# A change to a kernel

A Trainium2 kernel in raw Bass. Each change is traced through the code before it is run; then its result is given, and at the end why.

## The inputs

From the reference program:

~~~python
D_MODEL = 1024
BATCH = 1
SEQ = 1024
DEPTH = 2
HEAD_DIM = 64
ROPE_THETA = 10000.0
RMS_EPS = 1e-6
MIX_HALF = D_MODEL // 2
A_HEADS = MIX_HALF // HEAD_DIM
A_KV_HEADS = 2
IDX_HEADS = 8
IDX_DIM = 64
DSA_TOPK = 256
Q_BLOCK = 128
B_HEAD_DIM = 128
B_HEADS = MIX_HALF // B_HEAD_DIM
B_CHUNK = 64
C_WIDTH = MIX_HALF
C_BLOCKS = 8
C_BLOCK_W = C_WIDTH // C_BLOCKS
CONV_WIDTH = 4
RG_C = 8.0
D_HEADS = MIX_HALF // HEAD_DIM
D_KV_HEADS = 2
WINDOW = 128
MLP_HIDDEN = 4 * D_MODEL
N_EVEN = (DEPTH + 1) // 2
N_ODD = DEPTH // 2
EVEN_SPLITS = (A_HEADS * HEAD_DIM, A_KV_HEADS * HEAD_DIM, A_KV_HEADS * HEAD_DIM,
               IDX_HEADS * IDX_DIM, IDX_DIM, IDX_HEADS,
               MIX_HALF, MIX_HALF, MIX_HALF, MIX_HALF)
ODD_SPLITS = (C_WIDTH, C_WIDTH, D_HEADS * HEAD_DIM, D_KV_HEADS * HEAD_DIM, D_KV_HEADS * HEAD_DIM)
kernel_name = 'hybrid_dsa_hgrn2_rglru_swa_trunk'
~~~

The reference program's inputs, by name, type and shape:

~~~text
x: float32 [1, 1024, 1024]
positions: int32 [1, 1024]
norm_mix_g: float32 [2, 1024]
norm_mlp_g: float32 [2, 1024]
even_w_in: float32 [1, 1024, 3400]
even_w_out: float32 [1, 1024, 1024]
a_q_norm_g: float32 [1, 64]
a_k_norm_g: float32 [1, 64]
b_lb_logits: float32 [2, 512]
b_out_norm_g: float32 [1, 128]
odd_w_in: float32 [1, 1024, 1792]
odd_w_out: float32 [1, 1024, 1024]
c_conv_w: float32 [1, 4, 512]
c_conv_b: float32 [1, 512]
c_rgate_w: float32 [1, 8, 64, 64]
c_rgate_b: float32 [1, 512]
c_igate_w: float32 [1, 8, 64, 64]
c_igate_b: float32 [1, 512]
c_lambda: float32 [1, 512]
d_q_norm_g: float32 [1, 64]
d_k_norm_g: float32 [1, 64]
d_sinks: float32 [1, 8]
mlp_w_up: float32 [2, 1024, 4096]
mlp_w_down: float32 [2, 4096, 1024]
~~~

## The kernel

This version passes the check below. Parts that the changes do not touch are left out, as marked.

~~~python
from contextlib import ExitStack
import math
import numpy as np
import concourse.bass as bass
from concourse import mybir
ALU = mybir.AluOpType
ACT = mybir.ActivationFunctionType
AX_X = mybir.AxisListType.X
F32 = mybir.dt.float32
F32R = mybir.dt.float32r
BF16 = mybir.dt.bfloat16
F16 = mybir.dt.float16
I32 = mybir.dt.int32
I8 = mybir.dt.int8
P = 128
S = 1024
D = 1024
T = S // P
KC = D // P
HT = S // 2
HID = 4 * D
HD = 64
NH = 8
# ... lines 24 to 27 left out
MLP_ITERS = HID // P // MLP_GROUP
# ... lines 29 to 32 left out
R_GMIX, R_GMLP, R_CONVB, R_RB, R_IB, R_LAM, R_CONVW, R_LB, R_GB, R_AQ, R_AK, R_DQ, R_DK = (
# ... lines 34 to 37 left out
        self.engine, self.semaphore, self.value = engine, semaphore, 0
# ... lines 39 to 45 left out
    def link(self, instruction):
        self.wait(self.mark(instruction))
def build(nc, a, inv_freq, out, stop=None):
    with ExitStack() as ctx:
        base = (nc.sbuf_base + 31) // 32 * 32
        KB = 1024
        def at(name, off, shape, dt=F32):
            return nc.alloc_sbuf_tensor_at(name, shape, dt, offset=base + off)
        def sem(name):
            return ctx.enter_context(nc.semaphore(name))
        R_H, R_WH, R_WL, R_RAW, R_X, R_U, R_C = 0, 64 * KB, 96 * KB, 128 * KB, 136 * KB, 168 * KB, 200 * KB
        M1, M2 = R_WH + 16 * KB, R_WL + 16 * KB
        h_hi = at("h_hi", R_H, [P, KC, S], F32R)
        h_lo = at("h_lo", R_H + 32 * KB, [P, KC, S], F32R)
# ... lines 60 to 71 left out
        ident, head_ones, rot = const("ident", 128), const("head_ones", 128), const("rot", 128)
        lmask = at("lmask", co[0], [P, 7, P], I8)
        cbias = const("cbias", 256)
        cT = const("cT", N_ROWS)
        sinkb = const("sinkb", 8)
        ss, sd, rstd = const("ss", 8), const("sd", 8), const("rstd", 8)
        epsc, onec = const("epsc", 1), const("onec", 1)
# ... lines 79 to 82 left out
        rq = const("rq", 64)
        negm, rows, mx = const("negm", 16), const("rows", 16), const("mx", 4)
        es, rs = const("es", 8), const("rs", 8)
# ... lines 86 to 94 left out
        kT = at("kT", R_X + 18 * KB, [P, S])
        va = at("va", R_X + 22 * KB, [P, T, P])
        ikT = at("ikT", R_X + 26 * KB, [P, S])
# ... lines 98 to 103 left out
        iw = small("iw", 64)
        tkc, tkb, cnt, kth, sfl, thr, need, keep = (
            small(n, 8, I32 if n == "keep" else F32) for n in ("tkc", "tkb", "cnt", "kth", "sfl", "thr", "need", "keep"))
        qT = at("qT", R_U, [P, 4, S])
        iqT = at("iqT", R_U + 16 * KB, [P, 4, S])
# ... lines 109 to 116 left out
        sq = at("sq", M2 + 4 * KB, [P, 2, HT])
# ... lines 118 to 125 stand in the diff
        bh = at("bh", R_H + 48 * KB, [P, 4, S])
# ... lines 127 to 133 left out
        oc = at("oc", R_U, [P, 4, S])
# ... lines 135 to 150 stand in the diff
        scr_g = nc.dram_tensor("scr_g", (P, 4, S), F32, kind="Internal").ap()
# ... lines 152 to 173 left out
        U_OUT1 = U_MIX1 + len(MIX1)
# ... lines 175 to 198 left out
        raw_landed = [sem("raw_landed0"), sem("raw_landed1")]
        w_hi_ready, w_ready = sem("w_hi_ready"), sem("w_ready")
        x_landed = [sem(f"x_landed{t}") for t in range(T)]
        own_act, own_dve, own_pool = sem("own_act"), sem("own_dve"), sem("own_pool")
# ... lines 203 to 221 stand in the diff
            "s_ready", "q_moved", "b_moved")}
# ... lines 223 to 236 left out
        H_MLP0 = 2 * len(MIX0)
        H_MIX1 = H_MLP0 + 2 * MLP_GROUP * MLP_ITERS
        H_MLP1 = H_MIX1 + 2 * len(MIX1)
# ... lines 240 to 246 stand in the diff
            return ROPE0.index((kind, j, hf)) if layer == 0 else len(ROPE0) + ROPE1.index((kind, j, hf))
# ... lines 248 to 250 left out
        def unit_used(n):
# ... lines 252 to 263 left out
            return (proj_done, H_MLP1 + 8 * i + 2 * j + 2) if j < 4 else (down_done, G_MLP1 + 16 * i + 16)
# ... lines 265 to 280 stand in the diff
                if n >= 2:
                    sp.wait_ge(w_ready, n - 1)
                dst = w_raw[:, n % 2, :].rearrange("p (k c) -> p k c", k=KC)
                for where, src in pieces:
                    d = dst[:, :, where] if where is not None else w_raw[:, n % 2, :]
                    sp.dma_start(d, src).then_inc(raw_landed[n % 2], 16)
# ... lines 287 to 343 left out
        def _(pool):
# ... lines 345 to 367 left out
            def split_unit(n, extra=None):
                split_high(n, extra)
                split_low(n)
# ... lines 371 to 389 left out
            for c, k0, v in ((0, 32, -1.0), (32, 0, 1.0), (64, 96, -1.0), (96, 64, 1.0)):
                own.link(g.affine_select(out=rot[:, c:c + 32], in_=rot[:, c:c + 32], compare_op=ALU.not_equal,
                                         fill=v, base=-k0, pattern=[[-1, 32]], channel_multiplier=1))
# ... lines 393 to 399 stand in the diff
                own.link(g.memset(lmask[:, l, :], 1.0))
# ... lines 401 to 432 left out
            for n in range(U_MIX1, U_OUT1 + 4):
                split_unit(n)
                if n == U_MIX1:
                    pool.wait_ge(n_turned, 48)
# ... lines 437 to 445 stand in the diff
                return x_landed[t], 16
            g0 = {1: G_OUT0, 2: G_MLP0 + 16 * (MLP_ITERS - 1), 3: G_OUT1}[phase]
            return x_added, g0 + 2 * t + 2
        GAIN = [R_GMIX, R_GMLP, R_GMIX + 8, R_GMLP + 8]
        XN = [[xn, xn2], [xn, xn2], [xn], [xn, xn2]]
        @block.scalar
        def _(act):
            own = Count(act, own_act)
# ... lines 454 to 502 left out
            def query_root(layer):
                act.wait_ge(sq_used, 10 * layer + 8)
                s.activation(rq[:], ps[:, 6, 0:64], ACT.Sqrt, scale=1.0 / HD, bias=epsc[:]).then_inc(sdq_ready, 1)
            def values_part(i, dst, p, buf):
                act.wait_ge(proj_done, p + 1)
# ... lines 508 to 544 stand in the diff
                        j, hf = divmod(p, 2)
                        act.wait_ge(proj_done, 8 * i + (h0 + p + 1))
                        act.wait_ge(down_done, 16 * i + (g0 - 16 + 8 * (hf + 1)))
# ... lines 548 to 554 left out
            for kind, j, _ in MIX0[:11]:
                for hf in range(2):
# ... lines 557 to 565 left out
                    if kind == "ik":
                        act.wait_ge(iw_turned, hf + 1)
                        s.activation(iw[:, 32 * hf:32 * hf + 32].rearrange("p (t c) -> p t c", t=4),
                                     ps[:, 6, :].rearrange("p (t c) -> p t c", t=4)[:, :, HD:HD + 8], ACT.Copy,
                                     scale=float(np.float32(HD ** -0.5) * np.float32(8 ** -0.5))) \
                            .then_inc(iw_ready, 1)
# ... lines 572 to 579 stand in the diff
                s.activation(rl[:, n % 2, 0:w], ps[:, 6 + n % 2, 0:w], ACT.Relu).then_inc(sc_read, 1)
            act.wait_ge(sc_added, len(SC_ITEMS))
            act.wait_ge(rope_done, len(ROPE0))
            act.wait_ge(cs_saved, 32)
            nb = 0
            for kind, j, _ in MIX0[11:]:
                for hf in range(2):
                    tk = slice(hf * HT, (hf + 1) * HT)
                    src = ps[:, p % 4, :]
# ... lines 589 to 620 left out
            for j in range(4):
                s.activation(bT[:, j, :], bT[:, j, :], ACT.Ln).then_inc(lf_ready, 1)
            act.wait_ge(lf_ready, 4)
            act.dma_start(bh[:], bT[:]).then_inc(hg["b_moved"], 16)
# ... lines 625 to 632 stand in the diff
                c, l = divmod(n, 7)
# ... lines 634 to 694 left out
            for kind, j, _ in MIX1:
                for hf in range(2):
# ... lines 697 to 724 left out
                                query_root(1)
# ... lines 726 to 732 stand in the diff
        def _(dve):
            own = Count(dve, own_dve)
# ... lines 735 to 743 left out
            def norm_low(phase, t):
                for b in range(2):
                    dve.wait_ge(n_hi, 16 * phase + 2 * t + b + 1)
                    for k in range(4):
                        kc = 4 * b + k
                        dst = slice(t * P, (t + 1) * P)
# ... lines 750 to 812 left out
            def rotate(layer, kind, j, hf):
# ... lines 814 to 822 left out
                if kind in ("ak", "dk"):
# ... lines 824 to 826 left out
                    dst = (kT if layer == 0 else dkT)[:, tk]
                    v.tensor_tensor(dst, t2[:, b, :], xn[:, HT:2 * HT], ALU.mult).then_inc(rope_done, 1)
                else:
                    dst = {"iq": iqT, "aq": qT, "dq": dqT}[kind][:, j, tk] if kind != "ik" else ikT[:, tk]
# ... lines 831 to 836 left out
            dve.wait_ge(proj_done, 1)
# ... lines 838 to 840 left out
            link(v.tensor_copy(score[:, 0:P], cbias[:, P:2 * P]))
# ... lines 842 to 848 stand in the diff
                if h == 0:
                    v.tensor_scalar(dst, rl[:, n % 2, 0:w], iw[:, 8 * q:8 * q + 1], None, ALU.mult) \
                        .then_inc(sc_added, 1)
                else:
                    dve.wait_ge(sc_added, n)
# ... lines 854 to 859 left out
            def block_of(q):
                return score[:, SCOFF[q]:SCOFF[q] + (q + 1) * P]
            NB = T - 2
# ... lines 863 to 899 left out
            for q in range(2, T):
# ... lines 901 to 911 left out
                link(v.scalar_tensor_tensor(out=blk, in0=blk, scalar=thr[:, i:i + 1], in1=eq,
                                            op0=ALU.is_gt, op1=ALU.add))
# ... lines 914 to 919 stand in the diff
                if i == 0:
# ... lines 921 to 998 stand in the diff
                    tk, B = slice(c * P, (c + 1) * P), 1 << l
                    if n >= RING:
                        cc, ll = divmod(n - RING, 7)
                        dve.wait_ge(hg["att"], 8 * cc + ll + 2)
# ... lines 1003 to 1006 left out
                    if l == L_KL_ARG:
                        if c:
                            dve.wait_ge(hg["kl_turned"], c)
                        last = bh[:, :, c * P + P - 1:c * P + P].to_broadcast((P, 4, P))
# ... lines 1011 to 1125 left out
            for j in range(4):
                dve.wait_ge(oc_hi, j + 1)
                v.tensor_tensor(h_lo[:, j, :], oc[:, j, :], h_hi[:, j, :].bitcast(F32), ALU.subtract) \
                    .then_inc(oc_lo, 1)
# ... lines 1130 to 1136 stand in the diff
                adds(16 * i, G_MLP1)
        @block.tensor
        def _(pe):
            t_ = nc.tensor
# ... lines 1141 to 1151 left out
            def products(out_, lhs, rhs, first, last):
                (ah, al), (bh, bl) = lhs, rhs
                t_.matmul(out_, ah, bh, start=first, stop=False)
                t_.matmul(out_, ah, bl, start=False, stop=False)
                return t_.matmul(out_, al, bh, start=False, stop=last)
# ... lines 1157 to 1233 left out
            def turn_values(i, p, buf, n_rope):
                pe.wait_ge(proj_free, p + 1)
                pe.wait_ge(rot_read, n_rope)
                if i:
                    pe.wait_ge(v_ready, i)
# ... lines 1239 to 1296 stand in the diff
            for t in range(T):
# ... lines 1298 to 1312 left out
            for n, (kind, j, _) in enumerate(MIX0):
# ... lines 1314 to 1318 left out
                    p += 1
# ... lines 1320 to 1326 stand in the diff
                        w = min(512, (q + 1) * P - bk * 512)
# ... lines 1328 to 1342 stand in the diff
                if c < T:
# ... lines 1344 to 1430 left out
            pe.wait_ge(v_ready, nv)
            pe.wait_ge(sdq_ready, 2)
# ... lines 1433 to 1441 stand in the diff
                up_group(8 * i, H_MLP1, U_MLP1, 1)
# ... lines 1443 to 1462 left out
~~~

## The check

Each version is built for the chip and then run in the instruction-level simulator with its race detector on. The run must end, and the outputs must be finite and agree with the reference within bounds. A version can fail by a data race, a semaphore race, a deadlock, NaN or inf, wrong values, a read of memory that it has not written, or a refusal by the build. The simulator fills memory that was never written with NaN and refuses most reads of bytes that still belong to an earlier tile.

## Change 1, to the kernel above

~~~diff
--- before.py
+++ after.py
@@ -118,8 +118,23 @@
         t2 = at("t2", M2 + 8 * KB, [P, 2, HT])
         cdump = at("cdump", R_C, [P, 2, 1024], BF16)
         pref = at("pref", R_C + 2 * KB, [P, 1024], F16)
-        Lb = at("Lb", M2, [P, 2, 1024])
-        PTb = at("PTb", M2 + 8 * KB, [P, 2, T, P])
+        iqH = at("iqH", M1 + 12 * KB, [P, 2, 4, P], F32R)
+        ikH = at("ikH", M2 + 8 * KB, [P, S], F32R)
+        iqL = at("iqL", R_U + 16 * KB, [P, 4, S], F32R)
+        ikL = at("ikL", R_X + 26 * KB, [P, S], F32R)
+        Lb = at("Lb", M2, [P, 4, 1024])
+        PTHb = at("PTHb", M1, [P, 3, 512], F32R)
+        PTLb = at("PTLb", M1 + 6 * KB, [P, 3, 512], F32R)
+        qH0 = at("qH0", M1 + 12 * KB, [P, 2, 4, P], F32R)
+        qL0 = at("qL0", R_U, [P, 4, S], F32R)
+        kH0 = at("kH0", R_C, [P, S], F32R)
+        kL0 = at("kL0", R_X + 18 * KB, [P, S], F32R)
+        vH0 = at("vH0", R_X + 26 * KB, [P, T, P], F32R)
+        vL0 = at("vL0", R_X + 22 * KB, [P, T, P], F32R)
+        VPAD = HD * 4
+        vH0w = at("vH0w", R_X + 26 * KB - VPAD, [P, S + P], F32R)
+        vL0w = at("vL0w", R_X + 22 * KB - VPAD, [P, S + P], F32R)
+        iwR = at("iwR", R_X + 30 * KB, [P, HD], F32R)
         vB = at("vB", R_X, [P, T, 512])
         sbg = at("sbg", R_X + 16 * KB, [P, 4, S])
         qh = at("qh", R_H + 16 * KB, [P, 4, S])
@@ -135,16 +150,24 @@
         dqT = at("dqT", R_U + 16 * KB, [P, 4, S])
         aa, th, ii, rc = (at(n, R_U + (16 + 4 * i) * KB, [P, S]) for i, n in enumerate(("aa", "th", "ii", "rc")))
         gel = at("gel", M1 + 8 * KB, [P, 2, S])
-        dkT = at("dkT", M1 + 12 * KB, [P, S])
-        dv = at("dv", M2 + 12 * KB, [P, T, P])
+        dkT = at("dkT", M2 + 12 * KB, [P, S])
+        dv = at("dv", M1 + 12 * KB, [P, T, P])
         xpad = at("xpad", M2, [P, S + 8])
         xc = at("xc", M2 + 4128, [P, S])
         rr = at("rr", M2 + 8256, [P, S])
         vtmp1 = at("vtmp1", M1 + 8 * KB, [P, HT])
-        Ld = at("Ld", R_U, [P, 2, 256])
-        PTd = at("PTd", R_U + 2 * KB, [P, 2, 2, P])
+        Ld = at("Ld", R_U, [P, 4, 256])
+        PTHd = at("PTHd", R_U + 4 * KB, [P, 2, 512], F32R)
+        PTLd = at("PTLd", R_U + 8 * KB, [P, 2, 512], F32R)
+        qH1 = at("qH1", R_U + 12 * KB, [P, 2, 4, P], F32R)
+        qL1 = at("qL1", R_U + 16 * KB, [P, 4, S], F32R)
+        kH1 = at("kH1", R_C, [P, S], F32R)
+        kL1 = at("kL1", M2 + 12 * KB, [P, S], F32R)
+        vH1 = at("vH1", M1 + 8 * KB, [P, T, P], F32R)
+        vL1 = at("vL1", M1 + 12 * KB, [P, T, P], F32R)
+        vH1w = at("vH1w", M1 + 8 * KB - VPAD, [P, S + P], F32R)
+        vL1w = at("vL1w", M1 + 12 * KB - VPAD, [P, S + P], F32R)
         gw = at("gw", R_C, [P, 8, P])
-        on = at("on", R_C, [P, 512])
         ub = at("ub", R_C, [P, 2, HT])
         ps = ctx.enter_context(nc.psum_tensor("ps", [P, 8, 512], F32))
         scr_v = nc.dram_tensor("scr_v", (P, T, 512), F32, kind="Internal").ap()
@@ -203,19 +226,20 @@
         (const_landed, cs_saved, cs_landed, consts_built, tables_arg, tables_ready, ct_turned, ct_ready, small_arg,
          small_exp, n_sd, n_xn, n_turned, n_hi, n_lo, proj_done, proj_free, down_done, x_added, u_hi_ready, u_squared, u_ready,
          rot_done, rot_read, rope_done, sq_used, sdq_ready, sdk_ready, rq_ready, iw_turned, iw_ready, ik_copied,
-         v_turned, v_ready, sc_done, sc_read, sc_added, score_ready, vb_saved, lf_ready, b_ready, hb_landed,
+         v_turned, v_ready, sc_done, sc_read, sc_added, topk_done, iw_rounded, vb_saved, lf_ready, b_ready, hb_landed,
          masks_ready, gw_zero, gw_landed, conv_done, gate_done, gate_read, a_ready, frac_ready, root_ready, oc_ready,
          oc_hi, oc_lo, out_saved) = (sem(n) for n in (
              "const_landed cs_saved cs_landed consts_built tables_arg tables_ready ct_turned ct_ready small_arg "
              "small_exp n_sd n_xn n_turned n_hi n_lo proj_done proj_free down_done x_added u_hi_ready u_squared u_ready "
              "rot_done rot_read rope_done sq_used sdq_ready sdk_ready rq_ready iw_turned iw_ready ik_copied "
-             "v_turned v_ready sc_done sc_read sc_added score_ready vb_saved lf_ready b_ready hb_landed "
+             "v_turned v_ready sc_done sc_read sc_added topk_done iw_rounded vb_saved lf_ready b_ready hb_landed "
              "masks_ready gw_zero gw_landed conv_done gate_done gate_read a_ready frac_ready root_ready oc_ready "
              "oc_hi oc_lo out_saved").split())
+        ik_hi, ik_lo, iq_hi, iq_lo = sem("ik_hi"), sem("ik_lo"), sem("iq_hi"), sem("iq_lo")
         sg_saved = [sem("sg_saved0"), sem("sg_saved1")]
         att = [{n: sem(f"{n}{l}") for n in (
-            "qk_done", "masked", "negm_ready", "p_ready", "p_turned", "pt_act", "pt_dve", "pv_done",
-            "sink_arg", "sink_e", "o_ready", "o_turned", "o_hi", "o_lo")} for l in range(2)]
+            "k_hi", "v_hi", "k_lo", "v_lo", "q_hi", "q_lo", "qk_done", "masked", "negm_ready", "p_ready", "p_scaled",
+            "p_turned", "pt_hi", "pt_lo", "pv_done", "o_hi", "o_lo")} for l in range(2)]
         hg = {n: sem("hg_" + n) for n in (
             "diff", "exp", "prod", "att", "att_read", "kl_arg", "kl_exp", "kl", "kl_turned", "klT", "qe_exp", "qe",
             "last_exp", "o", "o_sq", "o_ss", "o_sd", "o_norm", "o_turned", "o_full", "o_hi", "o_lo", "s_done",
@@ -240,7 +264,9 @@
         G_OUT0, G_MLP0 = 0, 16
         G_OUT1 = G_MLP0 + 16 * MLP_ITERS
         G_MLP1 = G_OUT1 + 16
-        A_ITEMS = [(q, h) for q in range(T) for h in range(NH)]
+        PAIRS = [(0, 2), (1, 3), (4, 6), (5, 7)]
+        N_PAIRS = 4 * T
+        A_ITEMS = [(q, h) for q in range(T) for pair in PAIRS for h in pair]
         ROPE0 = [(k, j, hf) for k, j, _ in MIX0 if k in ("iq", "ik", "aq", "ak") for hf in range(2)]
         ROPE1 = [(k, j, hf) for k, j, _ in MIX1 if k in ("dq", "dk") for hf in range(2)]
         def rope_index(layer, kind, j, hf):
@@ -265,16 +291,19 @@
         SC_ITEMS = [(q, bk, h) for q in range(2, T) for bk in range((q * P + P + 511) // 512) for h in range(NH)]
         def key_blocks(layer, q):
             return list(range(q + 1)) if layer == 0 else list(range(max(q - 1, 0), q + 1))
-        def turn_groups(layer):
-            groups = []
-            for n, (q, h) in enumerate(A_ITEMS):
-                nk = len(key_blocks(layer, q))
-                for g in range(0, nk, 4):
-                    groups.append((n, g, min(4, nk - g)))
-            return groups
-        GROUPS = [turn_groups(0), turn_groups(1)]
-        FIRST_GROUP = [[min(i for i, g in enumerate(GROUPS[l]) if g[0] == n) for n in range(len(A_ITEMS))] +
-                       [len(GROUPS[l])] for l in range(2)]
+        GROUPS = [[(m, kb[g:g + 2], g) for m in range(N_PAIRS) for kb in [key_blocks(l, m // 4)]
+                   for g in range(0, len(kb), 2)] for l in range(2)]
+        def groups_of(layer, m):
+            return [i for i, g in enumerate(GROUPS[layer]) if g[0] == m]
+        def groups_to(layer, m):
+            return sum(g[0] < m for g in GROUPS[layer])
+        def output_halves(layer, u):
+            q, kv = divmod(u, 2)
+            k0 = 4 * layer + 2 * kv
+            for par in range(2):
+                part = slice(par * HD, par * HD + HD)
+                src = ps[part, 6 + kv, par * 2 * P:(par + 1) * 2 * P].rearrange("p (k c) -> p k c", k=2)
+                yield part, (slice(k0, k0 + 2), slice(q * P, (q + 1) * P)), src
         @block.sync
         def _(sp):
             def load_unit(n, pieces):
@@ -393,7 +422,7 @@
             window_and_causal_masks().then_inc(consts_built, 1)
             for n in range(U_OUT0 + 4):
                 split_unit(n)
-            pool.wait_ge(att[0]["pv_done"], len(A_ITEMS))
+            pool.wait_ge(att[0]["pv_done"], len(GROUPS[0]))
             for l in range(7):
                 B = 1 << l
                 v = lmask[:, l, :].rearrange("p (b j) -> p b j", j=2 * B)
@@ -437,9 +466,10 @@
                     g.memset(gw[:], 0.0).then_inc(gw_zero, 1)
             pool.wait_ge(sq_used, 20)
             pool.wait_ge(v_turned, N_VALUES)
-            for n in range(U_OUT1 + 4, U_OUT1 + 7):
+            for n in range(U_OUT1 + 4, U_OUT1 + 6):
                 split_unit(n, (rope_done, len(ROPE0) + len(ROPE1)))
-            split_unit(U_OUT1 + 7, (att[1]["pv_done"], len(A_ITEMS)))
+            split_unit(U_OUT1 + 6, (att[1]["pv_done"], len(GROUPS[1])))
+            split_unit(U_OUT1 + 7, (att[1]["pv_done"], len(GROUPS[1])))
             split_mlp(U_MLP1, G_OUT1 + 16)
         def x_ready(phase, t):
             if phase == 0:
@@ -508,37 +538,51 @@
                 s.activation(buf, ps[:, p % 4, :], ACT.Copy).then_inc(proj_free, 1)
                 act.wait_ge(v_turned, i + 1)
                 s.activation(dst, ps[:, 5, :].rearrange("p (t c) -> p t c", t=4), ACT.Copy).then_inc(v_ready, 1)
-            def attention(layer, L, PT):
-                A = att[layer]
-                N = len(A_ITEMS)
-                for n in range(N + 3):
-                    if n < N:
-                        q, h = A_ITEMS[n]
-                        w = len(key_blocks(layer, q)) * P
-                        c = 8 * (q % 2) + h
-                        act.wait_ge(A["negm_ready"], n + 1)
-                        s.activation(L[:, n % 2, 0:w], L[:, n % 2, 0:w], ACT.Exp, bias=negm[:, c:c + 1],
-                                     accum_out=rows[:, c:c + 1]).then_inc(A["p_ready"], 1)
-                    if 0 <= n - 1 < N:
-                        m = n - 1
-                        for i in range(FIRST_GROUP[layer][m], FIRST_GROUP[layer][m + 1]):
-                            if i % 2 == 0:
-                                _, g0, k = GROUPS[layer][i]
-                                act.wait_ge(A["p_turned"], i + 1)
-                                if m >= 2:
-                                    act.wait_ge(A["pv_done"], m - 1)
-                                s.activation(PT[:, m % 2, g0:g0 + k, :], ps[:, 4, 0:k * P]
-                                             .rearrange("p (k c) -> p k c", k=k), ACT.Copy).then_inc(A["pt_act"], 1)
-                    if 0 <= n - 2 < N and A_ITEMS[n - 2][1] == NH - 1 and layer == 1:
-                        act.wait_ge(A["sink_arg"], A_ITEMS[n - 2][0] + 1)
-                        s.activation(es[:], es[:], ACT.Exp).then_inc(A["sink_e"], 1)
-                    if 0 <= n - 3 < N and A_ITEMS[n - 3][1] == NH - 1:
-                        q = A_ITEMS[n - 3][0]
-                        act.wait_ge(A["o_turned"], q + 1)
-                        k0 = 4 * layer
-                        s.activation(h_hi[:, k0:k0 + 4, q * P:(q + 1) * P],
-                                     ps[:, 6 + q % 2, :].rearrange("p (k c) -> p k c", k=4), ACT.Copy) \
-                            .then_inc(A["o_hi"], 1)
+            def attention(layer, Q, QH, K, KH, V, VH, L, PTH):
+                A, R = att[layer], PTH.shape[1]
+                def query_high(q):
+                    if q >= 2:
+                        act.wait_ge(A["qk_done"], 8 * (q - 1))
+                    s.activation(QH[:, q % 2], Q[:, :, q * P:(q + 1) * P], ACT.Copy).then_inc(A["q_hi"], 1)
+                def probabilities(n):
+                    q, h = A_ITEMS[n]
+                    w = len(key_blocks(layer, q)) * P
+                    act.wait_ge(A["negm_ready"], n + 1)
+                    if n >= 4:
+                        act.wait_ge(A["p_scaled"], n - 3)
+                    bias = negm[:, n % 4:n % 4 + 1]
+                    if layer == 1:
+                        s.activation(es[:, n % 4:n % 4 + 1], sinkb[:, h:h + 1], ACT.Exp, bias=bias)
+                    s.activation(L[:, n % 4, 0:w], L[:, n % 4, 0:w], ACT.Exp, bias=bias,
+                                 accum_out=rows[:, n % 4:n % 4 + 1]).then_inc(A["p_ready"], 1)
+                def turned_high(g):
+                    _, kb, _ = GROUPS[layer][g]
+                    act.wait_ge(A["p_turned"], g + 1)
+                    if g >= R:
+                        act.wait_ge(A["pv_done"], g - R + 1)
+                    w = 2 * len(kb) * P
+                    s.activation(PTH[:, g % R, 0:w], ps[:, 4 + g % 2, 0:w], ACT.Copy).then_inc(A["pt_hi"], 1)
+                s.activation(KH[:], K[:], ACT.Copy).then_inc(A["k_hi"], 1)
+                query_high(0)
+                s.activation(VH[:], V[:], ACT.Copy).then_inc(A["v_hi"], 1)
+                for m in range(N_PAIRS + 2):
+                    before = groups_of(layer, m - 1)
+                    if m < N_PAIRS:
+                        probabilities(2 * m)
+                    for g in before[:1]:
+                        turned_high(g)
+                    if m < N_PAIRS:
+                        probabilities(2 * m + 1)
+                    for g in before[1:]:
+                        turned_high(g)
+                    if m % 4 == 1 and m // 4 + 1 < T:
+                        query_high(m // 4 + 1)
+                    if m % 2 == 1 and m >= 3:
+                        u = (m - 3) // 2
+                        act.wait_ge(A["pv_done"], groups_to(layer, 2 * u + 2))
+                        for part, dst, src in output_halves(layer, u):
+                            ins = s.activation(h_hi[part, dst[0], dst[1]], src, ACT.Copy)
+                        ins.then_inc(A["o_hi"], 1)
             def mlp(h0, g0, layer):
                 with act.Fori(0, MLP_ITERS) as i:
                     for p in range(2 * MLP_GROUP):
@@ -572,8 +616,18 @@
                     p += 1
             act.wait_ge(rope_done, rope_index(0, "ik", 0, 1) + 1)
             act.dma_start(ikT[HD:P, :], ikT[0:HD, :]).then_inc(ik_copied, 16)
+            def index_query_high(q):
+                if q >= 4:
+                    act.wait_ge(sc_done, max(n for n, i in enumerate(SC_ITEMS) if i[0] == q - 2) + 1)
+                s.activation(iqH[:, q % 2], iqT[:, :, q * P:(q + 1) * P], ACT.Copy).then_inc(iq_hi, 1)
+            act.wait_ge(rope_done, len(ROPE0))
+            act.wait_ge(ik_copied, 16)
+            s.activation(ikH[:], ikT[:], ACT.Copy).then_inc(ik_hi, 1)
+            index_query_high(2)
             for n, (q, bk, h) in enumerate(SC_ITEMS):
                 w = min(512, (q + 1) * P - bk * 512)
+                if bk == 0 and h == 2 and q + 1 < T:
+                    index_query_high(q + 1)
                 act.wait_ge(sc_done, n + 1)
                 if n >= 2:
                     act.wait_ge(sc_added, n - 1)
@@ -625,8 +679,12 @@
             act.wait_ge(sg_saved[0], 64)
             act.wait_ge(sg_saved[1], 64)
             act.wait_ge(vb_saved, 16 * nb)
-            attention(0, Lb, PTb)
-            act.wait_ge(att[0]["o_lo"], T)
+            act.wait_ge(cs_saved, 32)
+            act.wait_ge(hg["b_moved"], 16)
+            act.wait_ge(topk_done, 1)
+            s.activation(iwR[:], iw[:], ACT.Copy).then_inc(iw_rounded, 1)
+            attention(0, qT, qH0, kT, kH0, va, vH0, Lb, PTHb)
+            act.wait_ge(att[0]["o_lo"], 2 * T)
             act.dma_start(vB[:], scr_v).then_inc(hb_landed, 16)
             act.dma_start(sbg[:], scr_g).then_inc(hb_landed, 16)
             for n in range(HG_SLOTS):
@@ -726,7 +784,9 @@
                     p += 1
             for j in range(4):
                 s.activation(h_hi[:, j, :], oc[:, j, :], ACT.Copy).then_inc(oc_hi, 1)
-            attention(1, Ld, PTd)
+            act.wait_ge(oc_lo, 4)
+            act.wait_ge(rope_done, len(ROPE0) + len(ROPE1))
+            attention(1, dqT, qH1, dkT, kH1, dv, vH1, Ld, PTHd)
             norm(3)
             mlp(H_MLP1, G_MLP1, 1)
         @block.vector
@@ -842,7 +902,17 @@
             link(v.memset(score[:, P:2 * P], 0.0))
             link(v.tensor_copy(score[:, 2 * P:3 * P], cbias[:, P:2 * P]))
             dve.wait_ge(iw_ready, 2)
+            def index_query_low(q):
+                part = slice(q * P, (q + 1) * P)
+                dve.wait_ge(iq_hi, q - 1)
+                v.tensor_tensor(iqL[:, :, part], iqT[:, :, part], iqH[:, q % 2].bitcast(F32), ALU.subtract) \
+                    .then_inc(iq_lo, 1)
+            dve.wait_ge(ik_hi, 1)
+            v.tensor_tensor(ikL[:], ikT[:], ikH[:].bitcast(F32), ALU.subtract).then_inc(ik_lo, 1)
+            index_query_low(2)
             for n, (q, bk, h) in enumerate(SC_ITEMS):
+                if bk == 0 and h == 2 and q + 1 < T:
+                    index_query_low(q + 1)
                 w = min(512, (q + 1) * P - bk * 512)
                 dst = score[:, SCOFF[q] + bk * 512:SCOFF[q] + bk * 512 + w]
                 dve.wait_ge(sc_read, n + 1)
@@ -914,6 +984,9 @@
                 link(v.tensor_scalar(blk, blk, BIG, -BIG, ALU.mult, ALU.add))
                 diag = score[:, SCOFF[q] + q * P:SCOFF[q] + (q + 1) * P]
                 link(v.tensor_tensor(diag, diag, cbias[:, P:2 * P], ALU.add))
+            dve.wait_ge(own_dve, own.value)
+            v.memset(mx[:], 0.0).then_inc(topk_done, 1)
+            dve.wait_ge(topk_done, 1)
             def log_decay(i):
                 h, c = i // T, i % T
                 part = bh[:, h, c * P:(c + 1) * P]
@@ -921,78 +994,91 @@
                     dve.wait_ge(hg["b_moved"], 16)
                 v.tensor_tensor_scan(part, onec[:].to_broadcast((P, P)), part, 0.0, ALU.mult, ALU.add) \
                     .then_inc(b_ready, 1)
-            def attention(layer, L, PT, bias_of):
-                A = att[layer]
-                N = len(A_ITEMS)
-                nbank = 0
-                for n in range(N + 3):
-                    if layer == 0 and n < 4 * T:
-                        log_decay(n)
-                    if n < N:
-                        q, h = A_ITEMS[n]
-                        w = len(key_blocks(layer, q)) * P
-                        par = 8 * (q % 2)
-                        col = rq[:, 8 * q + 2 * (h % 4) + h // 4:8 * q + 2 * (h % 4) + h // 4 + 1]
-                        m0 = 2 * (n % 2)
-                        if n >= 2:
-                            dve.wait_ge(A["negm_ready"], n - 1)
-                            dve.wait_ge(A["p_turned"], FIRST_GROUP[layer][n - 1])
-                        dve.wait_ge(A["qk_done"], n + 1)
-                        for bk in range((w + 511) // 512):
-                            wb = min(512, w - bk * 512)
-                            v.tensor_tensor_reduce(L[:, n % 2, bk * 512:bk * 512 + wb],
-                                                   ps[:, 2 * (n % 2) + bk, 0:wb], bias_of(q)[:, bk * 512:bk * 512 + wb],
-                                                   col, -3e38, ALU.add, ALU.max, mx[:, m0 + bk:m0 + bk + 1]) \
-                                .then_inc(A["masked"], 1)
-                            nbank += 1
-                        dve.wait_ge(A["masked"], nbank)
-                        if w > 512:
-                            link(v.tensor_tensor(mx[:, m0:m0 + 1], mx[:, m0:m0 + 1], mx[:, m0 + 1:m0 + 2], ALU.max))
-                        if layer == 1:
-                            link(v.tensor_tensor(mx[:, m0:m0 + 1], mx[:, m0:m0 + 1], sinkb[:, h:h + 1], ALU.max))
-                        v.tensor_scalar(negm[:, par + h:par + h + 1], mx[:, m0:m0 + 1], -1.0, None, ALU.mult) \
-                            .then_inc(A["negm_ready"], 1)
-                    if 0 <= n - 1 < N:
-                        m = n - 1
-                        for i in range(FIRST_GROUP[layer][m], FIRST_GROUP[layer][m + 1]):
-                            if i % 2 == 1:
-                                _, g0, k = GROUPS[layer][i]
-                                dve.wait_ge(A["p_turned"], i + 1)
-                                if m >= 2:
-                                    dve.wait_ge(A["pv_done"], m - 1)
-                                v.tensor_copy(PT[:, m % 2, g0:g0 + k, :], ps[:, 5, 0:k * P]
-                                              .rearrange("p (k c) -> p k c", k=k)).then_inc(A["pt_dve"], 1)
-                    if 0 <= n - 2 < N and A_ITEMS[n - 2][1] == NH - 1:
-                        q = A_ITEMS[n - 2][0]
-                        par = 8 * (q % 2)
-                        den = rows[:, par:par + 8]
-                        if layer == 1:
-                            v.tensor_tensor(es[:], sinkb[:], negm[:, par:par + 8], ALU.add) \
-                                .then_inc(A["sink_arg"], 1)
-                            dve.wait_ge(A["sink_e"], q + 1)
-                            link(v.tensor_tensor(rs[:], den, es[:], ALU.add))
-                            den = rs[:]
-                        link(v.reciprocal(rs[:], den))
-                        dve.wait_ge(A["pv_done"], n - 1)
-                        if q:
-                            dve.wait_ge(A["o_turned"], q)
-                        v.tensor_tensor(on[:].rearrange("p (h c) -> p h c", h=NH),
-                                        ps[:, 6 + q % 2, :].rearrange("p (h c) -> p h c", h=NH),
-                                        rs[:].unsqueeze(2).to_broadcast((P, NH, HD)), ALU.mult) \
-                            .then_inc(A["o_ready"], 1)
-                    if 0 <= n - 3 < N and A_ITEMS[n - 3][1] == NH - 1:
-                        q = A_ITEMS[n - 3][0]
-                        k0 = 4 * layer
-                        dve.wait_ge(A["o_hi"], q + 1)
-                        dst = slice(q * P, (q + 1) * P)
-                        v.tensor_tensor(h_lo[:, k0:k0 + 4, dst], ps[:, 6 + q % 2, :].rearrange("p (k c) -> p k c", k=4),
-                                        h_hi[:, k0:k0 + 4, dst].bitcast(F32), ALU.subtract).then_inc(A["o_lo"], 1)
-            dve.wait_ge(proj_done, H_MLP0)
+            def attention(layer, Q, QH, QL, K, KH, KL, V, VH, VL, L, PTH, PTL, bias_of):
+                A, R = att[layer], PTH.shape[1]
+                nbank = [0]
+                def query_low(q):
+                    part = slice(q * P, (q + 1) * P)
+                    dve.wait_ge(A["q_hi"], q + 1)
+                    v.tensor_tensor(QL[:, :, part], Q[:, :, part], QH[:, q % 2].bitcast(F32), ALU.subtract) \
+                        .then_inc(A["q_lo"], 1)
+                def masked_logits(n):
+                    q, h = A_ITEMS[n]
+                    w = len(key_blocks(layer, q)) * P
+                    c = 8 * q + 2 * (h % 4) + h // 4
+                    m0 = 2 * (n % 2)
+                    if n >= 2:
+                        dve.wait_ge(A["negm_ready"], n - 1)
+                    if n >= 4:
+                        dve.wait_ge(A["p_scaled"], n - 3)
+                        dve.wait_ge(A["p_turned"], groups_to(layer, (n - 4) // 2 + 1))
+                    dve.wait_ge(A["qk_done"], n + 1)
+                    for bk in range((w + 511) // 512):
+                        wb = min(512, w - bk * 512)
+                        v.tensor_tensor_reduce(L[:, n % 4, bk * 512:bk * 512 + wb], ps[:, 2 * (n % 2) + bk, 0:wb],
+                                               bias_of(q)[:, bk * 512:bk * 512 + wb], rq[:, c:c + 1], -3e38,
+                                               ALU.add, ALU.max, mx[:, m0 + bk:m0 + bk + 1]) \
+                            .then_inc(A["masked"], 1)
+                        nbank[0] += 1
+                    dve.wait_ge(A["masked"], nbank[0])
+                    if w > 512:
+                        link(v.tensor_tensor(mx[:, m0:m0 + 1], mx[:, m0:m0 + 1], mx[:, m0 + 1:m0 + 2], ALU.max))
+                    if layer == 1:
+                        link(v.tensor_tensor(mx[:, m0:m0 + 1], mx[:, m0:m0 + 1], sinkb[:, h:h + 1], ALU.max))
+                    v.tensor_scalar(negm[:, n % 4:n % 4 + 1], mx[:, m0:m0 + 1], -1.0, None, ALU.mult) \
+                        .then_inc(A["negm_ready"], 1)
+                def scale(n):
+                    q, h = A_ITEMS[n]
+                    w = len(key_blocks(layer, q)) * P
+                    c = slice(n % 4, n % 4 + 1)
+                    dve.wait_ge(A["p_ready"], n + 1)
+                    if n >= 4:
+                        dve.wait_ge(A["p_scaled"], n - 3)
+                    if layer == 1:
+                        link(v.tensor_tensor(rows[:, c], rows[:, c], es[:, c], ALU.add))
+                    link(v.reciprocal(rs[:, c], rows[:, c]))
+                    v.tensor_scalar(L[:, n % 4, 0:w], L[:, n % 4, 0:w], rs[:, c], None, ALU.mult) \
+                        .then_inc(A["p_scaled"], 1)
+                def turned_low(g):
+                    _, kb, _ = GROUPS[layer][g]
+                    dve.wait_ge(A["pt_hi"], g + 1)
+                    if g >= R:
+                        dve.wait_ge(A["pv_done"], g - R + 1)
+                    w = 2 * len(kb) * P
+                    v.tensor_tensor(PTL[:, g % R, 0:w], ps[:, 4 + g % 2, 0:w], PTH[:, g % R, 0:w].bitcast(F32),
+                                    ALU.subtract).then_inc(A["pt_lo"], 1)
+                dve.wait_ge(A["k_hi"], 1)
+                v.tensor_tensor(KL[:], K[:], KH[:].bitcast(F32), ALU.subtract).then_inc(A["k_lo"], 1)
+                query_low(0)
+                dve.wait_ge(A["v_hi"], 1)
+                v.tensor_tensor(VL[:], V[:], VH[:].bitcast(F32), ALU.subtract).then_inc(A["v_lo"], 1)
+                for m in range(N_PAIRS + 2):
+                    before = groups_of(layer, m - 1)
+                    if m < N_PAIRS:
+                        masked_logits(2 * m)
+                        masked_logits(2 * m + 1)
+                        scale(2 * m)
+                    for g in before[:1]:
+                        turned_low(g)
+                    if m < N_PAIRS:
+                        scale(2 * m + 1)
+                    for g in before[1:]:
+                        turned_low(g)
+                    if layer == 0 and m < 4 * T:
+                        log_decay(m)
+                    if m % 4 == 1 and m // 4 + 1 < T:
+                        query_low(m // 4 + 1)
+                    if m % 2 == 1 and m >= 3:
+                        u = (m - 3) // 2
+                        dve.wait_ge(A["o_hi"], u + 1)
+                        for part, dst, src in output_halves(layer, u):
+                            ins = v.tensor_tensor(h_lo[part, dst[0], dst[1]], src,
+                                                  h_hi[part, dst[0], dst[1]].bitcast(F32), ALU.subtract)
+                        ins.then_inc(A["o_lo"], 1)
             dve.wait_ge(hg["q_moved"], 16)
-            attention(0, Lb, PTb, lambda q: block_of(q))
+            attention(0, qT, qH0, qL0, kT, kH0, kL0, va, vH0, vL0, Lb, PTHb, PTLb, lambda q: block_of(q))
             dve.wait_ge(b_ready, 4 * T)
-            dve.wait_ge(att[0]["o_turned"], T)
-            dve.wait_ge(att[0]["o_lo"], T)
+            dve.wait_ge(att[0]["o_lo"], 2 * T)
             for n in range(HG_SLOTS):
                 c, l = divmod(n, 7)
                 if c < T:
@@ -1130,7 +1216,7 @@
             dve.wait_ge(rope_done, len(ROPE0) + len(ROPE1))
             dve.wait_ge(consts_built, 2)
             dve.wait_ge(oc_lo, 4)
-            attention(1, Ld, PTd, lambda q: cbias[:, (P if q == 0 else 0):2 * P])
+            attention(1, dqT, qH1, qL1, dkT, kH1, kL1, dv, vH1, vL1, Ld, PTHd, PTLd, lambda q: cbias[:, (P if q == 0 else 0):2 * P])
             add_and_norm(3, G_OUT1)
             with dve.Fori(0, MLP_ITERS) as i:
                 mlp_body(8 * i, 16 * i, H_MLP1, G_MLP1, 1)
@@ -1239,58 +1325,70 @@
                 for t in range(4):
                     ins = t_.transpose(ps[:, 5, t * P:(t + 1) * P], buf[:, t * P:(t + 1) * P], ident[:])
                 ins.then_inc(v_turned, 1)
-            def attention(layer, Q, K, V, L, PT):
-                A = att[layer]
-                N = len(A_ITEMS)
+            def attention(layer, QH, QL, KH, KL, VH, VL, L, PTH, PTL):
+                A, R = att[layer], PTH.shape[1]
                 masked = [0]
                 for q, h in A_ITEMS:
                     masked.append(masked[-1] + (len(key_blocks(layer, q)) * P + 511) // 512)
-                for n in range(N + 3):
-                    if n < N:
-                        q, h = A_ITEMS[n]
-                        kb = key_blocks(layer, q)
-                        w = len(kb) * P
-                        part = slice(h // 4 * HD, h // 4 * HD + HD)
-                        if n >= 2:
-                            pe.wait_ge(A["masked"], masked[n - 1])
-                        for bk in range((w + 511) // 512):
-                            wb = min(512, w - bk * 512)
-                            k0 = kb[0] * P + bk * 512
-                            ins = t_.matmul(ps[:, 2 * (n % 2) + bk, 0:wb], Q[part, h % 4, q * P:(q + 1) * P],
-                                            K[part, k0:k0 + wb], start=True, stop=True)
-                        ins.then_inc(A["qk_done"], 1)
-                    if 0 <= n - 1 < N:
-                        m = n - 1
-                        pe.wait_ge(A["p_ready"], m + 1)
-                        for i in range(FIRST_GROUP[layer][m], FIRST_GROUP[layer][m + 1]):
-                            _, g0, k = GROUPS[layer][i]
-                            if i >= 2:
-                                pe.wait_ge(A["pt_act"] if i % 2 == 0 else A["pt_dve"], i // 2)
-                            for b in range(k):
-                                ins = t_.transpose(ps[:, 4 + i % 2, b * P:(b + 1) * P],
-                                                   L[:, m % 2, (g0 + b) * P:(g0 + b + 1) * P], ident[:])
-                            ins.then_inc(A["p_turned"], 1)
-                    if 0 <= n - 2 < N:
-                        m = n - 2
-                        q, h = A_ITEMS[m]
-                        kb = key_blocks(layer, q)
-                        last_group = FIRST_GROUP[layer][m + 1] - 1
-                        for i in (last_group, last_group - 1):
-                            if i >= 0:
-                                pe.wait_ge(A["pt_act"] if i % 2 == 0 else A["pt_dve"], i // 2 + 1)
-                        if h == 0 and q >= 2:
-                            pe.wait_ge(A["o_lo"], q - 1)
-                        for b, key in enumerate(kb):
-                            ins = t_.matmul(ps[:, 6 + q % 2, h * HD:(h + 1) * HD], PT[:, m % 2, b, :],
-                                            V[:, key, h // 4 * HD:h // 4 * HD + HD], start=(b == 0),
-                                            stop=(b == len(kb) - 1))
-                        ins.then_inc(A["pv_done"], 1)
-                    if 0 <= n - 3 < N and A_ITEMS[n - 3][1] == NH - 1:
-                        q = A_ITEMS[n - 3][0]
-                        pe.wait_ge(A["o_ready"], q + 1)
-                        for b in range(4):
-                            ins = t_.transpose(ps[:, 6 + q % 2, b * P:(b + 1) * P], on[:, b * P:(b + 1) * P], ident[:])
-                        ins.then_inc(A["o_turned"], 1)
+                def logits(n):
+                    q, h = A_ITEMS[n]
+                    kb = key_blocks(layer, q)
+                    w = len(kb) * P
+                    part = slice(h // 4 * HD, h // 4 * HD + HD)
+                    if n % 8 == 0:
+                        pe.wait_ge(A["q_lo"], q + 1)
+                    if n >= 2:
+                        pe.wait_ge(A["masked"], masked[n - 1])
+                    for bk in range((w + 511) // 512):
+                        wb = min(512, w - bk * 512)
+                        ks = slice(kb[0] * P + bk * 512, kb[0] * P + bk * 512 + wb)
+                        ins = products(ps[:, 2 * (n % 2) + bk, 0:wb],
+                                       (QH[part, q % 2, h % 4, :], QL[part, h % 4, q * P:(q + 1) * P]),
+                                       (KH[part, ks], KL[part, ks]), True, True)
+                    ins.then_inc(A["qk_done"], 1)
+                def turn_probabilities(g):
+                    m, kb, b0 = GROUPS[layer][g]
+                    pe.wait_ge(A["p_scaled"], 2 * m + 2)
+                    if g >= 2:
+                        pe.wait_ge(A["pt_lo"], g - 1)
+                    for b in range(len(kb)):
+                        for e in range(2):
+                            ins = t_.transpose(ps[:, 4 + g % 2, (2 * b + e) * P:(2 * b + e + 1) * P],
+                                               L[:, (2 * m + e) % 4, (b0 + b) * P:(b0 + b + 1) * P], ident[:])
+                    ins.then_inc(A["p_turned"], 1)
+                def outputs(g):
+                    m, kb, b0 = GROUPS[layer][g]
+                    q, kv = m // 4, PAIRS[m % 4][0] // 4
+                    last = key_blocks(layer, q)[-1]
+                    pe.wait_ge(A["pt_lo"], g + 1)
+                    if g == 0:
+                        pe.wait_ge(A["v_lo"], 1)
+                        if layer == 1:
+                            pe.wait_ge(w_ready, U_OUT1 + 6)
+                    if m % 2 == 0 and b0 == 0 and q >= 1:
+                        pe.wait_ge(A["o_lo"], m // 2 - 1)
+                    for b, key in enumerate(kb):
+                        c0 = HD + key * P + kv * HD - m % 2 * HD
+                        vh, vl = VH[:, c0:c0 + P], VL[:, c0:c0 + P]
+                        cs = slice(2 * b * P, 2 * (b + 1) * P)
+                        ins = products(ps[:, 6 + kv, m % 2 * 2 * P:(m % 2 + 1) * 2 * P],
+                                       (vh, vl), (PTH[:, g % R, cs], PTL[:, g % R, cs]),
+                                       b0 + b == 0, key == last)
+                    ins.then_inc(A["pv_done"], 1)
+                pe.wait_ge(A["k_lo"], 1)
+                logits(0)
+                logits(1)
+                for m in range(N_PAIRS + 1):
+                    ahead = [n for n in (2 * m + 2, 2 * m + 3) if n < len(A_ITEMS)]
+                    for g in groups_of(layer, m - 1):
+                        turn_probabilities(g)
+                        if ahead:
+                            logits(ahead.pop(0))
+                        if g >= 1:
+                            outputs(g - 1)
+                    for n in ahead:
+                        logits(n)
+                outputs(len(GROUPS[layer]) - 1)
             pe.wait_ge(const_landed, 16 * N_CONST_DMAS)
             pe.wait_ge(consts_built, 1)
             t_.transpose(ps[:, 7, 0:N_ROWS], crow[:], ident[0:N_ROWS, 0:N_ROWS]).then_inc(ct_turned, 1)
@@ -1320,7 +1418,7 @@
                 if n == 10:
                     follow(0, *pending)
                     pending = None
-                    pe.wait_ge(ik_copied, 16)
+                    pe.wait_ge(ik_lo, 1)
                     pe.wait_ge(sdq_ready, 1)
                     pe.wait_ge(sdk_ready, 2)
                     for m, (q, bk, h) in enumerate(SC_ITEMS):
@@ -1328,15 +1426,19 @@
                         part = slice(h % 2 * HD, h % 2 * HD + HD)
                         if m >= 2:
                             pe.wait_ge(sc_read, m - 1)
-                        t_.matmul(ps[:, 6 + m % 2, 0:w], iqT[part, h // 2, q * P:(q + 1) * P],
-                                  ikT[part, bk * 512:bk * 512 + w], start=True, stop=True).then_inc(sc_done, 1)
+                        if bk == 0 and h == 0:
+                            pe.wait_ge(iq_lo, q - 1)
+                        ks = slice(bk * 512, bk * 512 + w)
+                        products(ps[:, 6 + m % 2, 0:w],
+                                 (iqH[part, q % 2, h // 2, :], iqL[part, h // 2, q * P:(q + 1) * P]),
+                                 (ikH[part, ks], ikL[part, ks]), True, True).then_inc(sc_done, 1)
             follow(0, *pending)
             pe.wait_ge(proj_free, H_MLP0)
             pe.wait_ge(v_ready, nv)
             pe.wait_ge(sc_read, len(SC_ITEMS))
             pe.wait_ge(rope_done, len(ROPE0))
-            attention(0, qT, kT, va, Lb, PTb)
-            pe.wait_ge(att[0]["o_lo"], T)
+            attention(0, qH0, qL0, kH0, kL0, vH0w, vL0w, Lb, PTHb, PTLb)
+            pe.wait_ge(att[0]["o_lo"], 2 * T)
             pe.wait_ge(hg["q_moved"], 16)
             for n in range(HG_SLOTS):
                 c, l = divmod(n, 7)
@@ -1433,9 +1535,9 @@
             pe.wait_ge(sdk_ready, 4)
             pe.wait_ge(rope_done, len(ROPE0) + len(ROPE1))
             pe.wait_ge(proj_free, H_MLP1)
-            attention(1, dqT, dkT, dv, Ld, PTd)
+            attention(1, qH1, qL1, kH1, kL1, vH1w, vL1w, Ld, PTHd, PTLd)
             pe.wait_ge(oc_lo, 4)
-            pe.wait_ge(att[1]["o_lo"], T)
+            pe.wait_ge(att[1]["o_lo"], 2 * T)
             out_projection(3, U_OUT1, G_OUT1)
             pe.wait_ge(n_lo, 64)
             with pe.Fori(0, MLP_ITERS) as i:
~~~

### Trace

1. Hunks, in order.
   - Buffers: adds iqH, ikH, iqL, ikL; Lb becomes 4 slots; adds PTHb/PTLb (3 slots), qH0..vL0, windows vH0w/vL0w shifted by 256 bytes, and iwR.
   - Layer 1: dkT and dv swap places; adds Ld 4 slots, PTHd/PTLd, qH1..vL1 and windows; `on` goes.
   - Semaphores: score_ready becomes topk_done and iw_rounded; ik_hi/lo and iq_hi/lo are added; the att set is new.
   - Tables: PAIRS, A_ITEMS, GROUPS, output_halves.
   - Pool: pv_done now counts groups; unit U_OUT1+6 is gated too.
   - ACT, DVE, PE: attention rewritten with high/low splits, index scoring split, waits moved.

2. Layer 0 space. Lb is 4*4 KB = 16 KB at M2 = 112 KB, ending at 128 KB = R_RAW. PTHb is 6 KB, PTLb runs from 6 to 12 KB, and qH0 is 4 KB at M1+12, ending at 96 KB = R_WL. In layer 1, Ld spans 0-4, PTHd 4-8, PTLd 8-12, qH1 12-16 and qL1 16-32 KB of R_U. Of these, nothing live together overlaps.

3. Do the windows read unwritten bytes? `c0 = HD + key * P + kv * HD - m % 2 * HD`.
   - kv=0, odd m, key=0: c0=0, so 64 floats before vH0 are read. That is the tail of vL0; before vL0 is the tail of kL0. Both are F32R and written before v_lo (k_lo precedes it on DVE).
   - kv=1, even m, key=7: c0=1024, so V columns 960..1087. Past vH0 lies iwR, 64 floats; past vL0 lies the start of vH0.
   - iwR is written on ACT before VH, and VH's `v_hi` leads to `v_lo`, which PE waits on.
   - iw_rounded has no printed waiter, but ACT is strict FIFO by the Trainium skill's TensorE page, and the v_hi chain follows it.

4. Layer 1 windows. Before vH1 are the last bytes below M1+8 KB; after vL1 is R_WL. The old gate on U_OUT1+7 fits 4 KB slots, with +7 on M1+12/M2+12 and +4, +5 on M1+0..8; the slot map itself is left out. PE waits `w_ready, U_OUT1 + 6`, so units through +5 are whole. Units +6 and +7 wait for all pv_done. The bytes are finite and stable.

5. Do the extra 64 output rows matter? For m even, heads (0,2) land in partitions 0-63, columns 0-255; for m odd, heads (1,3) land in 64-127, columns 256-511. output_halves reads exactly those into chunks k0, k0+1, which is h//2. kv=1 uses bank 7 and chunks +2, +3. The unused halves are never read.

6. Accumulation flags. The odd pair's start clears bits for the whole bank, as the skill's PSUM page says, but not data. The even pair has finished by then, since outputs(g) run in order. No partial sum is lost.

7. Index scoring. ACT copies iqT block q, increments iq_hi; DVE waits q-1 and overwrites in place as iqL; PE waits iq_lo q-1. For q=2 the value is 1, for q=3 it is 2, for q=7 it is 6. Slot q%2 is refilled after sc_done of q-2, which also implies DVE's read. ikL overwrites ikT after ik_hi, itself after ik_copied 16. ikH lies on t2, and ACT waits rope_done len(ROPE0) first. PE has run its last `follow` at n == 10 before waiting ik_lo, so no cycle appears.

8. Slots in attention. masked_logits(4) waits p_scaled 1 and p_turned groups_to(1)=1, so L[0] is scaled and transposed. Exp(n) waits p_scaled n-3 before reusing rows and es. The old negm at n%4 was read before p_ready(n-4), which p_scaled(n-4) follows. PTH slot g%3 waits pv_done g-2; in layer 1 slot g%2 waits g-1. PSUM banks 4/5: transposition g waits pt_lo g-1, after both ACT and DVE read g-2. Banks 6/7: pair 4 waits o_lo 1, the earlier use of bank 6.

9. Can it deadlock?
   - Start: PE issues logits 0 and 1, then in m=0 logits 2 and 3 as DVE masks. DVE scale(0), scale(1) follow ACT. PE m=1 turns g=0 after p_scaled 2; ACT, after Exp(2), copies it.
   - Middle, m=29 (q=7, four groups per pair): turn(g0) needs scale(57), done in DVE trip 28. logits(60) needs items through 58, masked at the start of trip 29. outputs(g0) follows turn(g0+1) and needs turned_low(g0), placed after scale(58). ACT does Exp(58), high(g0), Exp(59), then the rest, matching. turned_high(g) needs outputs(g-3), already issued after turn(g-2).
   - R=2: it needs outputs(g-2), issued after turn(g-1).
   - End: m=33 drains u=15 after the final outputs. query_high at m=29 would be q=8 and is excluded.

10. Unit drains. ACT at odd m waits groups_to(m-1), pairs through m-2. Their last output is issued in PE trip m after the first turn of pair m-1, whose p_scaled comes from DVE trip m-1. PE's o_lo m//2-1 is met by drain trip m-1. The totals are 16 = 2T, matching the three new waits. log_decay still runs 32 times, so b_ready 4*T holds.

11. Same-engine reads. ACT reads dv, which ACT wrote. oc_lo 4 is waited first; it follows oc_hi, issued after the dv copies on that FIFO. es and rows are read on DVE after p_ready. Layer 1 links the add before reciprocal. mx is covered by masked and negm_ready.

12. The swap of dkT and dv. rr ends at M2+12352, 64 bytes into dkT. t2 covers the rest of rr, and rotate fills t2 before dkT, so DVE must already be past rr. dv now lies on gel's second half, written by ACT after v_turned. PE's `rot_read, n_rope` ties that to DVE rotations, which follow the recurrence, as they must because dqT covers aa..rc. The exact MIX1 waits are left out.

13. M1 reuse in layer 0. ACT waits sg_saved, vb_saved, cs_saved, b_moved and topk_done before kH0, qH0 and vH0. kH0 lies on cdump/pref, closed by topk_done after `own_dve`. The q_moved source lines are left out; DVE waits on it before its own writes, but ACT's copy into qH0 does not, which remains the least visible spot.

14. Forecast: no printed line fails. The riskiest access is the PE window read past V into iwR and the weight slots, closed by v_lo and `w_ready, U_OUT1 + 6`. A pass is the likelier result, with a data race in left-out staging as the main alternative.

Verdict before the run: it passes the check (chance of passing: 77 in 100).

### Result

The version read memory that it had not written, or went out of bounds.

~~~text
RuntimeError: Attempt to read data for sbuf tensor vH0w_130 (id: 87) accessed memory that's potentially conflicting with
  - vH0_128 (line 53, 
~~~

## Trying a fix

The message refuses a read through `vH0w_130` (id 87) because its bytes potentially conflict with `vH0_128`; the list is cut after "line 53,". ACT writes V through `VH`, which is `vH0`; no printed line writes `vH0w`. PE receives `vH0w`. Its first window has key 0, kv 0, m 0, so `c0` is 64 and lies wholly inside `vH0`: written bytes, but another tensor's. The line passing `vH0w, vL0w` sets it off; `vL0w`, `vH1w` and `vL1w` have the same slip. PE must read through the writing tensors. Joining tensors would not suit layer 1 as it is placed, where the margins reach likely weight slots. Reading `VH[:, key, :]` puts kv's result on partitions `kv * HD` onward, so `output_halves` must read there and move it to the destination half.

~~~diff
--- before.py
+++ after.py
@@ -132,7 +132,4 @@
         vH0 = at("vH0", R_X + 26 * KB, [P, T, P], F32R)
         vL0 = at("vL0", R_X + 22 * KB, [P, T, P], F32R)
-        VPAD = HD * 4
-        vH0w = at("vH0w", R_X + 26 * KB - VPAD, [P, S + P], F32R)
-        vL0w = at("vL0w", R_X + 22 * KB - VPAD, [P, S + P], F32R)
         iwR = at("iwR", R_X + 30 * KB, [P, HD], F32R)
         vB = at("vB", R_X, [P, T, 512])
@@ -166,6 +163,4 @@
         vH1 = at("vH1", M1 + 8 * KB, [P, T, P], F32R)
         vL1 = at("vL1", M1 + 12 * KB, [P, T, P], F32R)
-        vH1w = at("vH1w", M1 + 8 * KB - VPAD, [P, S + P], F32R)
-        vL1w = at("vL1w", M1 + 12 * KB - VPAD, [P, S + P], F32R)
         gw = at("gw", R_C, [P, 8, P])
         ub = at("ub", R_C, [P, 2, HT])
@@ -303,5 +298,5 @@
             for par in range(2):
                 part = slice(par * HD, par * HD + HD)
-                src = ps[part, 6 + kv, par * 2 * P:(par + 1) * 2 * P].rearrange("p (k c) -> p k c", k=2)
+                src = ps[kv * HD:kv * HD + HD, 6 + kv, par * 2 * P:(par + 1) * 2 * P].rearrange("p (k c) -> p k c", k=2)
                 yield part, (slice(k0, k0 + 2), slice(q * P, (q + 1) * P)), src
         @block.sync
@@ -1369,6 +1364,5 @@
                         pe.wait_ge(A["o_lo"], m // 2 - 1)
                     for b, key in enumerate(kb):
-                        c0 = HD + key * P + kv * HD - m % 2 * HD
-                        vh, vl = VH[:, c0:c0 + P], VL[:, c0:c0 + P]
+                        vh, vl = VH[:, key, :], VL[:, key, :]
                         cs = slice(2 * b * P, 2 * (b + 1) * P)
                         ins = products(ps[:, 6 + kv, m % 2 * 2 * P:(m % 2 + 1) * 2 * P],
@@ -1438,5 +1432,5 @@
             pe.wait_ge(sc_read, len(SC_ITEMS))
             pe.wait_ge(rope_done, len(ROPE0))
-            attention(0, qH0, qL0, kH0, kL0, vH0w, vL0w, Lb, PTHb, PTLb)
+            attention(0, qH0, qL0, kH0, kL0, vH0, vL0, Lb, PTHb, PTLb)
             pe.wait_ge(att[0]["o_lo"], 2 * T)
             pe.wait_ge(hg["q_moved"], 16)
@@ -1536,5 +1530,5 @@
             pe.wait_ge(rope_done, len(ROPE0) + len(ROPE1))
             pe.wait_ge(proj_free, H_MLP1)
-            attention(1, qH1, qL1, kH1, kL1, vH1w, vL1w, Ld, PTHd, PTLd)
+            attention(1, qH1, qL1, kH1, kL1, vH1, vL1, Ld, PTHd, PTLd)
             pe.wait_ge(oc_lo, 4)
             pe.wait_ge(att[1]["o_lo"], 2 * T)
~~~

Every V read now goes through the tensor that ACT or DVE wrote, in both layers, and no window leaves V. Each product still writes 128 partitions, so the accumulation flags and all semaphore counts stay. The new risk is the evacuation, where source and destination start on different partitions in half of the copies and subtractions; the subtraction has only one SBUF input. Layer 1 has not yet been reached by the run, so a hidden race there is possible. Chance of passing: 72 in 100.

The patched version passed the check.

The run confirms that with V read through `VH` and `VL` the reported refusal is gone, and that moving halves between partitions agrees with the reference; the patched version was not run on a chip. The patch removes the refused reads and adds no wait. It leaves the `iwR` copy and PE's `w_ready, U_OUT1 + 6` wait without a padding read to serve. That layer 1's margins reach weight slots was a guess at left-out lines.

## Why change 1 failed

The check decides by allocation: bytes written through one tensor are refused to most reads through another, even at the same address. Before the change PE sliced V directly, with `V[:, key, h // 4 * HD:h // 4 * HD + HD]`, from `va` and `dv` themselves.

On a chip the reported read would be harmless: v_hi and then v_lo order the V write before it at the same address. Padding columns feed only output rows that `output_halves` never reads. This follows from the code; not run.

The trace in hindsight. Step 3 went wrong in what it concluded. It asked whether the windows read unwritten bytes and answered its first case with "Both are F32R and written before v_lo". It checked bytes and dtype, but assumed that a write through one name counts for a read through another.

Step 4 repeats this for layer 1. "The bytes are finite and stable" does not answer ownership of the bytes below M1+8 KB or from R_WL. The patched version drops those windows too. Step 14's "no printed line fails" falls with steps 3 and 4: the line that passes `vH0w, vL0w` to PE is printed.

Step 10 miscounts: the diff has four waits on `o_lo` for `2 * T`, one each on ACT and DVE and two on PE, not three. The total of 16 is right.

To carry over. When a change reads bytes through an allocation that overlaps another, list the writers under that exact tensor name: ordered, finite bytes written through another allocation are still refused to most reads by this checker, while a slice of the allocation that wrote them is not refused on that ground.
